# A change to a kernel

A Trainium2 kernel in Tile. Each change is traced through the code before it is run; then its result is given, and at the end why.

## The inputs

From the reference program:

~~~python
D_MODEL = 1024
BATCH = 1
SEQ = 256
DEPTH = 2
CHUNK = 64
N_MIXERS = 2
N_ATTN_LAYERS = (DEPTH + 1) // 2
N_REC_LAYERS = DEPTH // 2
N_HEADS = 16
HEAD_DIM = D_MODEL // N_HEADS
LEFT_CHUNKS = 8
BAND_CHUNKS = LEFT_CHUNKS + 1
BAND = BAND_CHUNKS * CHUNK
MAX_REL_DIST = 128
N_REL = 2 * MAX_REL_DIST + 1
NEG_INF = -1e30
D_RNN = D_MODEL
N_RG_BLOCKS = 8
RG_BLOCK = D_RNN // N_RG_BLOCKS
CONV_WIDTH = 4
RG_C = 8.0
D_FF = 4 * D_MODEL
RMS_EPS = 1e-6
DEPTH_2 = 1
HEAD_DIM_2 = 64
ATTN_WIDTH = D_MODEL // 2
N_ATTN_HEADS = ATTN_WIDTH // HEAD_DIM_2
N_KV_HEADS = 2
KV_WIDTH = N_KV_HEADS * HEAD_DIM_2
WINDOW = 128
BLOCK = 128
ROPE_THETA = 500000.0
ROTARY_DIM = HEAD_DIM_2 // 4
POOL_WINDOWS = (2, 4, 8, 16)
N_POOL_GROUPS = len(POOL_WINDOWS)
POOL_WIDTH = D_MODEL // 2
POOL_GROUP_WIDTH = POOL_WIDTH // N_POOL_GROUPS
MIX_WIDTH = ATTN_WIDTH + POOL_WIDTH
IN_WIDTH = ATTN_WIDTH + 2 * KV_WIDTH + POOL_WIDTH
D_FF_2 = 2816
EPS = 1e-6
_drawn_inputs = setup_inputs
def setup_inputs(seed=0):
    out = dict(first_inputs(seed))
    for name, value in second_inputs(seed + 1).items():
        if name != "x":
            out[name + "_2"] = value
    return out
def setup_inputs(seed=0):
    import zlib
    import numpy as np
    out = dict(_drawn_inputs(seed))
    spreads = {}
    factors = {'rec_b_ga': 28.226,
     'rec_b_gx': 8.0,
     'rec_b_o': 4.418,
     'sink_logits_2': 30.501,
     'ffn2_norm_2': 3.067}
    for name, (base, spread) in spreads.items():
        noise = np.random.default_rng([zlib.crc32(name.encode()), seed]).standard_normal(out[name].shape)
        drawn = base * np.exp(spread * noise) if base else spread * noise
        out[name] = jnp.asarray(drawn.astype(out[name].dtype))
    for name, factor in factors.items():
        out[name] = (out[name] * factor).astype(out[name].dtype)
    return out
~~~

## The kernel

This version passes the check below. Parts that the changes do not touch are left out, as marked.

~~~python
from collections import deque
from contextlib import ExitStack, contextmanager, nullcontext
import concourse.bass as bass
import concourse.tile as tile
from concourse import mybir
from concourse._compat import with_exitstack
from concourse.masks import make_identity
F32 = mybir.dt.float32
F32R = mybir.dt.float32r
AF = mybir.ActivationFunctionType
ALU = mybir.AluOpType
P = 128
T = 256
D = 1024
KD = D // P
EPS = 1e-6
NEG = -1e30
MOST = 3.0e38
NFF = 32
NFF2 = 22
URGENT = 1000
WHOLE = slice(0, 512)
HALVES = slice(0, 256), slice(256, 512)
AHEAD = 3
AFTER = ((3, 4), (4, 6))
TAIL = 5
T_N = (5, 6)
PARKED = {4: 0, 8: 1, 12: 2, 20: 3}
C_BIN, C_CW, C_CB, C_BGA, C_BGX, C_AP, C_PS = 0, 16, 48, 56, 64, 72, 80
N_COL = 84
R_MIX0, R_MLP0, R_MIX1, R_MLP1, R_FIN, R_FFN1, R_MIX2, R_FFN2, R_FIN2, R_BO = range(10)
def flat(ap):
    return ap.rearrange("p t n -> p (t n)")
def blk(x, n):
    return x[:, n * T : (n + 1) * T]
def run(gen):
    for _ in gen:
        pass
def weave(gen, n, side, late=0):
    done = 0
    for i, _ in enumerate(gen):
        upto = min(len(side), max(i + 1 - late, 0) * len(side) // n)
        while done < upto:
            side[done]()
            done += 1
    for f in side[done:]:
        f()
def rest():
    pass
class Core:
    def __init__(self, ctx, tc, a):
        self.tc = tc
        self.nc = nc = tc.nc
        self.a = a
        def pool(name, bufs, **kw):
            return ctx.enter_context(tc.tile_pool(name=name, bufs=bufs, **kw))
        self.const = pool("const", 1)
        self.raw = pool("raw", 4)
# ... lines 59 to 67 left out
        self.ps = pool("ps", 8, space=bass.MemoryType.PSUM)
        self.ident = self.const.tile([P, P], F32, name="ident")
        make_identity(nc, self.ident)
        self.mhalf = self.const.tile([P, 1], F32, name="mhalf")
        nc.vector.memset(self.mhalf, -0.5)
        self.h = [self.const.tile([P, D], F32, name=f"h{t}") for t in range(2)]
        self.plan, self.at, self.loaded, self.fetched = [], {}, 0, 0
        self.high, self.low, self.held, self.hold = {}, {}, deque(), False
        self.side, self.step = deque(), 0
        self.primed, self.home, self.limit, self.gate = [], {}, None, None
    def psum(self, name):
        return self.ps.tile([P, 512], F32, tag="ps", name=name)
    def slot(self, name):
        return self.big.tile([P, 2048], F32, tag="big", name=name)
    def split(self, hi, lo, src):
        high = self.nc.scalar.activation(hi, src, AF.Copy).ins
        return high, self.rest(lo, src, hi)
    def rest(self, lo, src, hi):
        return self.nc.vector.tensor_tensor(
            out=lo, in0=src, in1=hi.bitcast(F32), op=ALU.subtract
        ).ins
    def planned(self, name, src, n=1024):
        for i in range(src.shape[0]):
            self.at[name, i] = len(self.plan)
            self.plan.append((name, i, src[i], n))
    def load(self, upto):
        while self.loaded < min(len(self.plan), upto, self.limit or upto):
            nm, j, src, n = self.plan[self.loaded]
            if (nm, j) in self.high:
                self.loaded += 1
                continue
            self.fetch(self.loaded + 1)
            raw = self.home.pop((nm, j))
            hi = self.wh.tile([P, 1024], F32R, tag="wh", name=f"wh_{nm}_{j}")
            self.nc.scalar.activation(hi[:, :n], raw[:, :n], AF.Copy)
            self.high[nm, j] = hi
            self.held.append((nm, j, n, raw, hi))
            if not self.hold:
                self.lows()
            self.loaded += 1
    def park(self, name, i):
        src = self.plan[self.at[name, i]][2]
        raw = self.raw.tile([P, 1024], F32, tag="raw", name=f"raw_{name}_{i}")
        self.fed = self.nc.sync.dma_start(raw, src).ins
        both = self.big.tile([P, 2048], F32R, tag="big", name=f"wp_{name}_{i}")
        hi, lo = both[:, :1024], both[:, 1024:]
        self.split(hi, lo, raw)
        self.high[name, i], self.low[name, i] = hi, lo
    def fetch(self, upto):
        for i in range(max(self.loaded, self.fetched), upto):
            nm, j, src, n = self.plan[i]
            raw = self.raw.tile([P, 1024], F32, tag="raw", name=f"raw_{nm}_{j}")
            self.fed = self.nc.sync.dma_start(raw[:, :n], src).ins
            self.home[nm, j] = raw
            self.fetched = i + 1
    def lows(self, n=None):
        while self.held and n != 0:
            n = n and n - 1
            nm, j, n, raw, hi = self.held.popleft()
            lo = self.wl.tile([P, 1024], F32R, tag="wl", name=f"wl_{nm}_{j}")
            self.rest(lo[:, :n], raw[:, :n], hi[:, :n])
            self.low[nm, j] = lo
    def weights(self, name, i, low=False):
        self.load(self.at[name, i] + (1 if self.hold else 1 + AHEAD))
        if low and (name, i) not in self.low:
            self.lows()
        return (self.low if low else self.high)[name, i]
    def approach(self, name, i):
        self.end = self.at[name, i] + 1
        while self.end < len(self.plan) and self.plan[self.end][:2] in self.high:
            self.end += 1
        self.fetch(self.end + 2)
        with self.tc.issue_after(self.gate) if self.gate is not None else nullcontext():
            self.load(self.end + 2)
        self.hold, self.gate = True, None
    def nearer(self, n):
        with self.tc.issue_after(self.squared):
            self.load(self.end + n)
    def release(self):
        if self.hold:
            self.hold = False
            with self.behind():
                self.lows()
    @contextmanager
    def behind(self):
        with self.tc.issue_after(self.turned[0]), self.tc.issue_after(self.turned[1]):
            yield
    def urgent(self):
        return self.tc.high_priority(offset=URGENT)
    def first(self, f):
        with self.urgent():
            f()
    def prime(self, func, after=None):
        o = self.sm.tile([P, 1], F32, tag="prime", name=f"prime_{len(self.primed)}")
        self.primed.append(func)
        with self.tc.issue_after(after) if after is not None else nullcontext():
            self.nc.scalar.activation(o, self.mhalf, func)
    def gain(self, row, name):
        t = self.gb.tile([P, D], F32, tag="gb", name=name)
        with self.tc.issue_after(self.fed):
            self.nc.sync.dma_start(t, self.a["rows"][row : row + 1, :].to_broadcast([P, D]))
        return [t[:, n * 512 : (n + 1) * 512] for n in range(2)]
    def spread(self, row, name):
        nc = self.nc
        one = self.const.tile([1, P], F32, name="one")
        nc.vector.memset(one, 1.0)
        t = self.gb.tile([P, D], F32, tag="gb", name=f"row_{name}")
        nc.sync.dma_start(t[0:1, :], self.a["rows"][row : row + 1, :])
        out = []
        for n in range(2):
            out.append(self.psum(f"{name}_{n}"))
            nc.tensor.matmul(out[n], one, t[0:1, n * 512 : (n + 1) * 512], start=True, stop=True)
        return out
    def b_gen(self, xt, blocks, evac, fill=0, mid=(), late=(3, 4), whole=None):
        nc = self.nc
        def high(ps, chunk, fb, j, t=None):
            hi = self.weights(chunk[0], 2 * chunk[1] + j).rearrange("p (k n) -> p k n", n=256)
            for kk in range(4):
                k = 4 * j + kk
                if t is None:
                    o, x = ps, xt[:, k].rearrange("p t s n -> p (t s n)")
                else:
                    o, x = ps[:, t * T : (t + 1) * T], xt[:, k, t].rearrange("p s n -> p (s n)")
                nc.tensor.matmul(
                    o, hi[:, kk, fb * P : (fb + 1) * P], x, start=k == 0 and t != 1, stop=False
                )
        def low(ps, chunk, fb, j):
            lo = self.weights(chunk[0], 2 * chunk[1] + j, True).rearrange("p (k n) -> p k n", n=256)
            o = ps.rearrange("p (t s n) -> p t s n", t=2, s=2)[:, :, 0, :]
            for kk in range(4):
                k = 4 * j + kk
                nc.tensor.matmul(
                    o, lo[:, kk, fb * P : (fb + 1) * P], xt[:, k, :, 0, :], start=False, stop=k == KD - 1
                )
        def summed(ps, chunk, fb, j):
            hi, lo = (
                self.weights(chunk[0], 2 * chunk[1] + j, low).rearrange("p (k n) -> p k n", n=256)
                for low in (False, True)
            )
            for kk in range(4):
                k = 4 * j + kk
                for w, part in ((hi, 0), (hi, 1), (lo, 0)):
                    nc.tensor.matmul(
                        ps, w[:, kk, fb * P : (fb + 1) * P], xt[:, k, :, part, :],
                        start=k == 0 and w is hi and not part, stop=k == KD - 1 and w is lo,
                    )
        def done(chunk, fb, ps):
            evac(chunk[0], chunk[2] + fb, ps.rearrange("p (t s n) -> p t s n", t=2, s=2))
        mid = list(mid)
        first = [(c, fb) for c in blocks[:fill] for fb in range(2)]
        acc = []
        for i, (c, fb) in enumerate(first):
# ... lines 220 to 233 left out
        for i, ((c, fb), ps) in enumerate(zip(first, acc)):
# ... lines 235 to 266 left out
    def join(self, out, ps, name, bias=None, scale=1.0):
        nc = self.nc
        tb = self.tmp.tile([P, 2, P], F32, tag="tb", name=f"tb_{name}")
        if bias is None:
            nc.scalar.activation(tb, ps[:, :, 1, :], AF.Copy, scale=scale)
        else:
            nc.scalar.activation(tb, ps[:, :, 1, :], AF.Identity, bias=bias)
        if scale == 1.0:
            nc.vector.tensor_tensor(out=out, in0=ps[:, :, 0, :], in1=tb, op=ALU.add)
        else:
            nc.vector.scalar_tensor_tensor(
                out=out, in0=ps[:, :, 0, :], scalar=scale, in1=tb, op0=ALU.mult, op1=ALU.add
            )
    def stationary(self, name, src):
        parts = {}
        def chunk(i):
            if i not in parts:
                hl = [
                    self.lhs.tile([P, 512], F32R, tag=f"l{s}", name=f"l{s}_{name}_{i}") for s in range(2)
                ]
                with self.urgent():
                    self.split(hl[0], hl[1], src(i))
                parts[i] = hl
            return parts[i]
        def lhs(k, t, s):
            return chunk(k // 2)[s][:, (k % 2) * T + t * P : (k % 2) * T + (t + 1) * P]
        return lhs
    def a_gen(self, name, nk, lhs, evac, head=0, mid=(), tail=4, hook=(), late=0, half=False):
        nc = self.nc
        acc = {}
        def bank(t, n):
            if (t, n) not in acc:
                acc[t, n] = self.psum(f"a_{name}_{t}{n}")
            return acc[t, n]
        def high(k, t, n, part):
            w = self.weights(name, k)[:, n * 512 : (n + 1) * 512]
            nc.tensor.matmul(bank(t, n), lhs(k, t, part), w, start=k == 0 and not part, stop=False)
        def low(k, t, n):
            w = self.weights(name, k, True)[:, n * 512 : (n + 1) * 512]
            nc.tensor.matmul(bank(t, n), lhs(k, t, 0), w, start=False, stop=k == nk - 1)
        def mm(k, t, n):
            high(k, t, n, 0)
            high(k, t, n, 1)
            low(k, t, n)
        mid, hook = list(mid), list(hook)
        for t in range(2 if head else 0):
            for k in range(head):
                for part in range(2):
                    for n in range(2):
                        high(k, t, n, part)
                for n in range(2 if k else 0):
                    low(k - 1, t, n)
                if t == 0 and k >= head - 2 and mid:
                    mid.pop(0)()
                yield
            for n in range(2):
                low(head - 1, t, n)
        for f in mid:
            f()
        for k in range(head, nk - tail):
            for t in range(2):
                for n in range(2):
                    mm(k, t, n)
                yield
        normed = bool(hook)
        if normed:
            self.approach(name, nk - 1)
        for t in range(2):
            for n in range(2):
                for i, k in enumerate(range(nk - tail, nk)):
                    mm(k, t, n)
                    if t == 1 and n == 1 and i >= late and hook:
                        hook.pop(0)()
                        if not hook:
                            with self.urgent(), self.behind():
                                evac(1, 0, bank(1, 0), WHOLE)
                    if k == nk - 1 and not (hook and t and not n):
                        with self.urgent():
                            for cc in HALVES if half and t and n else (WHOLE,):
                                evac(t, n, bank(t, n)[:, cc], cc)
                        if normed:
                            self.nearer(AFTER[t][n])
                    yield
    def later(self, delay, f):
        self.side.append((self.step + delay, f))
    def stepped(self, gen):
        for _ in gen:
            self.step += 1
            while self.side and self.side[0][0] <= self.step:
                self.side.popleft()[1]()
            yield
    def flush(self):
        while self.side:
            self.side.popleft()[1]()
class Norm:
    def __init__(self, c, row, name, scale=None, spread=False):
        self.c, self.name, self.scale = c, name, scale
        self.g = (c.spread if spread else c.gain)(row, f"g_{name}")
        self.sums, self.hn = {}, {}
        self.x = None
    def evac(self, t, n, ps, cc=WHOLE):
        c, nc = self.c, self.c.nc
        h = self.part(c.h[t], n, cc)
        if self.scale is None:
            nc.vector.tensor_tensor(out=h, in0=ps, in1=h, op=ALU.add)
        else:
            nc.vector.scalar_tensor_tensor(
                out=h, in0=ps, scalar=self.scale, in1=h, op0=ALU.mult, op1=ALU.add
            )
        self.stat(t, n, cc)
        if n == 1 and cc.stop == 512:
            self.finish(t)
    def part(self, x, n, cc=WHOLE):
        return x[:, n * 512 + cc.start : n * 512 + cc.stop]
    def token(self, t):
        if t not in self.hn:
            self.hn[t] = self.c.tok.tile([P, D], F32, tag="hn", name=f"hn_{self.name}{t}")
        return self.hn[t]
    def stat(self, t, n, cc=WHOLE):
        self.square(t, self.part(self.c.h[t], n, cc), self.part(self.token(t), n, cc))
    def square(self, t, x, junk, i=0):
        c = self.c
        parts = self.sums.setdefault((t, i), [])
        ss = c.sm.tile([P, 1], F32, tag=f"ss{i}", name=f"ss{i}_{self.name}{t}_{len(parts)}", bufs=6)
        c.squared = c.nc.scalar.activation(
            junk, x, AF.Square, scale=1.0 / 32.0, accum_out=ss
        ).ins
        parts.append(ss)
    def sum(self, t, i=0, least=EPS):
        c = self.c
        parts = self.sums.pop((t, i))
        v = c.sm.tile([P, 1], F32, tag=f"v{i}", name=f"v{i}_{self.name}{t}")
        c.nc.vector.scalar_tensor_tensor(
            out=v, in0=parts[0], scalar=least, in1=parts[1], op0=ALU.add, op1=ALU.add
        )
        for ss in parts[2:]:
            c.nc.vector.tensor_tensor(out=v, in0=v, in1=ss, op=ALU.add)
        return v
    def power(self, v, name):
        r = self.c.sm.tile([P, 1], F32, tag="r", name=f"r_{name}")
        self.c.nc.gpsimd.tensor_tensor(out=r, in0=v, in1=self.c.mhalf, op=ALU.pow)
        return r
    def finish(self, t):
        r = self.power(self.sum(t), f"{self.name}{t}")
        for n in range(2):
            self.c.nc.vector.scalar_tensor_tensor(
                out=self.part(self.hn[t], n), in0=self.part(self.c.h[t], n), scalar=r, in1=self.g[n],
                op0=ALU.mult, op1=ALU.mult,
            )
    def turned(self, t):
        def half(n):
            c = self.c
            if self.x is None:
                self.x = c.xt.tile([P, KD, 2, 2, P], F32R, tag="xt", name=f"xt_{self.name}")
            ps = c.psum(f"tr_{self.name}{t}_{n}")
            for i in range(4):
                c.nc.tensor.transpose(
                    ps[:, i * P : (i + 1) * P], self.hn[t][:, n * 512 + i * P : n * 512 + (i + 1) * P],
                    c.ident,
                )
            k = slice(4 * n, 4 * n + 4)
            with c.urgent():
                c.turned = c.split(
                    self.x[:, k, t, 0, :], self.x[:, k, t, 1, :], ps.rearrange("p (k n) -> p k n", n=P)
                )
        return [lambda: half(0), lambda: half(1)]
class Norm2(Norm):
    def __init__(self, c, row, row2, name):
        super().__init__(c, row, name)
        self.g2 = c.gain(row2, f"g2_{name}")
        self.r = {}
    def evac(self, t, n, ps, cc=WHOLE):
        c, nc = self.c, self.c.nc
        h, hn = (self.part(x, n, cc) for x in (c.h[t], self.token(t)))
        nc.vector.tensor_tensor(out=hn, in0=ps, in1=h, op=ALU.add)
        nc.vector.tensor_tensor(out=h, in0=hn, in1=self.g[n][:, cc], op=ALU.mult)
        for i, src in enumerate((hn, h)):
            junk = c.tmp.tile([P, 512], F32, tag="s", name=f"junk{i}_{self.name}{t}{n}{cc.start}", bufs=4)
            self.square(t, src, junk[:, cc], i)
        if n == 1 and cc.stop == 512:
            self.finish(t)
    def finish(self, t):
        c, nc = self.c, self.c.nc
        v, u = self.sum(t), self.sum(t, 1, 0.0)
        w = c.sm.tile([P, 1], F32, tag="w", name=f"w_{self.name}{t}")
        nc.vector.scalar_tensor_tensor(out=w, in0=v, scalar=EPS, in1=u, op0=ALU.mult, op1=ALU.add)
        r12 = self.power(w, f"{self.name}{t}_2")
        self.r[t] = self.power(v, f"{self.name}{t}")
        for n in range(2):
            nc.vector.scalar_tensor_tensor(
                out=self.part(self.hn[t], n), in0=self.part(c.h[t], n), scalar=r12, in1=self.g2[n],
                op0=ALU.mult, op1=ALU.mult,
            )
    def turned(self, t):
        first, second = super().turned(t)
        def after():
            second()
            with self.c.behind():
                for u in range(2):
                    self.c.nc.scalar.activation(self.c.h[u], self.c.h[u], AF.Copy, scale=self.r[u])
        return [first, after if t else second]
class Last(Norm):
    def __init__(self, c, row, name, out, scale):
        super().__init__(c, row, name, scale)
        self.out = out
    def stat(self, t, n, cc=WHOLE):
        c, nc = self.c, self.c.nc
        h = self.part(c.h[t], n, cc)
        junk = c.tmp.tile([P, 512], F32, tag="s", name=f"junk_{self.name}{t}{n}{cc.start}", bufs=4)
        if t and n and cc.start:
            parts = self.sums[t, 0]
            ss = c.sm.tile([P, 1], F32, tag="ss0", name=f"ss0_{self.name}_last", bufs=6)
# ... lines 479 to 487 left out
    def gained(self, t, n):
        self.c.nc.vector.tensor_tensor(
            out=self.part(self.token(t), n), in0=self.part(self.c.h[t], n), in1=self.g[n], op=ALU.mult
        )
    def finish(self, t):
        nc = self.c.nc
        r = self.power(self.sum(t), f"{self.name}{t}")
        if t:
            self.gained(t, 1)
        for n in (1, 0):
            hn = self.part(self.hn[t], n)
            if n:
                nc.vector.tensor_scalar_mul(hn, hn, r)
            else:
                nc.scalar.activation(hn, hn, AF.Copy, scale=r)
            nc.sync.dma_start(self.out[0, t * P : (t + 1) * P, n * 512 : (n + 1) * 512], hn)
@with_exitstack
def forward(ctx: ExitStack, tc, a, out):
    nc = tc.nc
    c = Core(ctx, tc, a)
    ctx.enter_context(tc.manual_schedule(engines={mybir.EngineType.PE}))
    def fetch(t):
        for n in range(2):
            cc = slice(n * 512, (n + 1) * 512)
            nc.sync.dma_start(c.h[t][:, cc], a["x"][0, t * P : (t + 1) * P, cc])
    norm = Norm(c, R_MIX0, "mix0", spread=True)
    fetch(0)
    c.planned("v", a["w_v"])
    with c.urgent():
        for n in range(2):
            norm.stat(0, n)
        norm.finish(0)
    c.hold = True
    c.load(1)
    for i, f in enumerate(norm.turned(0)):
        f()
        with c.behind():
            if not i:
                c.lows()
            else:
                c.hold = False
            c.load(2 + i)
            if not i:
                fetch(1)
    with c.urgent(), c.behind():
        for n in range(2):
            norm.stat(1, n)
# ... lines 535 to 539 left out
    def mlp_plan(i):
        c.planned(f"m{i}", a["w_m1"][i])
        c.planned(f"n{i}", a["w_m2"][i])
    def ffn_plan(i):
        for j in range(NFF2 // 2):
            c.planned(f"g{i}_{j}", a[f"w_g{i}"][2 * j : 2 * j + 2])
            c.planned(f"u{i}_{j}", a[f"w_u{i}"][2 * j : 2 * j + 2])
        c.planned(f"d{i}", a[f"w_d{i}"])
# ... lines 548 to 552 left out
    for half in range(2):
        c.planned(f"i{half}", a["w_qkv2"][4 * half : 4 * half + 4], 768)
        c.planned(f"p{half}", a["w_pc"][2 * half : 2 * half + 2])
    c.planned("mo", a["w_mo"])
    ffn_plan(2)
    cols = c.const.tile([P, N_COL], F32, name="cols")
    norm = attention(c, norm, cols)
    norm = mlp(c, 0, norm, lambda: Norm(c, R_MIX1, "mix1"))
    norm = recurrent(c, norm, cols)
    norm = mlp(c, 1, norm, lambda: Norm2(c, R_FIN, R_FFN1, "ffn1"))
    norm = ffn(c, 1, norm, lambda: Norm(c, R_MIX2, "mix2", 0.5))
    norm = mixer(c, norm, cols)
    ffn(c, 2, norm, lambda: Last(c, R_FIN2, "fin2", out, 0.5))
def attention(c, norm, cols):
    nc, a = c.nc, c.a
    xt = norm.x
    vt = c.slot("vt")
    def evac_v(t, n, ps, cc):
        nc.scalar.activation(vt[:, t * D + n * 512 : t * D + (n + 1) * 512], ps, AF.Copy)
    run(c.a_gen(
        "v", KD, lambda k, t, s: xt[:, k, t, s, :], evac_v, head=5, mid=norm.turned(1), tail=3,
    ))
    qt, kt, ot = c.slot("qt"), c.slot("kt"), c.slot("ot")
    bias = [c.slot(f"bias{i}") for i in range(2)]
    for i in range(2):
        nc.sync.dma_start(bias[i], a["bias"][i])
        nc.gpsimd.memset(bias[i].rearrange("p (h u) -> p h u", u=T)[0:64, :, 192:256], NEG)
    def evac(name, f, ps):
        dst = blk(qt if name[0] == "q" else kt, f)
        with c.urgent():
            c.join(
                dst.rearrange("p (t n) -> p t n", n=P), ps, f"{name}_{f}",
                scale=0.125 if name[0] == "q" else 1.0,
            )
    state = {}
    def scores(f):
        ps = [c.psum(f"s_{f}_{e}") for e in range(2)]
        for t in (1, 0):
            for e in range(2):
                p0 = e * 64
                q, k = blk(qt, f)[p0 : p0 + 64, :], blk(kt, f)[p0 : p0 + 64, :]
                nc.tensor.matmul(
                    ps[e][:, t * 128 : t * 256 + 128], q[:, t * 128 : (t + 1) * 128],
                    k[:, 0 : (t + 1) * 128], start=True, stop=True,
                )
        for e in range(2):
            hd = 2 * f + e
            b = blk(bias[hd // 8], hd % 8)
            s = c.tmp.tile([P, 512], F32, tag="s", name=f"sc_{hd}", bufs=4)
            nm, sums, rc = (c.sm.tile([P, 2], F32, tag=f"a{i}", name=f"a{i}_{hd}") for i in range(3))
            parts = ((0, slice(0, 128), b[:, 128:256]), (1, slice(128, 384), b))
            for t, cc, bb in parts:
                nc.vector.tensor_tensor_reduce(
                    out=s[:, cc], in0=ps[e][:, cc], in1=bb, scale=-1.0, scalar=MOST,
                    op0=ALU.add, op1=ALU.min, accum_out=nm[:, t : t + 1],
                )
            for t, cc, bb in parts:
                nc.scalar.activation(
                    s[:, cc], s[:, cc], AF.Exp, bias=nm[:, t : t + 1], scale=-1.0,
                    accum_out=sums[:, t : t + 1],
                )
            nc.vector.reciprocal(out=rc, in_=sums)
            for t, cc, bb in parts:
                nc.vector.tensor_scalar_mul(s[:, cc], s[:, cc], rc[:, t : t + 1])
            state["s", hd] = s
    def turn(hd):
        s = state.pop(("s", hd))
        pp = c.psum(f"pt_{hd}")
        for i in range(3):
            cc = slice(i * P, (i + 1) * P)
            nc.tensor.transpose(pp[:, cc], s[:, cc], c.ident)
        pt = c.tmp.tile([P, 512], F32, tag="pt", name=f"pts_{hd}", bufs=2)
        c.last = c.gate = nc.scalar.activation(pt[:, 0:384], pp[:, 0:384], AF.Copy).ins
        state["pt", hd] = pt
    def apply(f):
        oc = c.psum(f"o_{f}")
        for t in range(2):
            for e in range(2):
                hd = 2 * f + e
                pt = state["pt", hd]
                nc.tensor.matmul(
                    oc[e * 64 : (e + 1) * 64, t * 128 : 256], vt[:, t * D + hd * 64 : t * D + (hd + 1) * 64],
                    pt[:, t * 256 : t * 128 + 256], start=t == 0, stop=t == 1,
                )
        nc.scalar.activation(blk(ot, f), oc[:, 0:256], AF.Copy)
    def pairs(first, last):
        side = []
        for i in range(first, last):
            if i < 8:
                side.append(lambda i=i: scores(i))
            else:
                side.append(rest)
            if 0 <= i - 2 < 8:
                side.append(lambda i=i: apply(i - 2))
            if 0 <= i - 1 < 8:
                side.append(lambda i=i: turn(2 * i - 2))
                side.append(lambda i=i: turn(2 * i - 1))
        return [lambda f=f: c.first(f) for f in side]
    for j in range(4):
        gen = c.b_gen(xt, [(f"q{j}", 0, 2 * j), (f"k{j}", 0, 2 * j)], evac)
        weave(gen, 8, pairs(2 * j - 2, 2 * j) if j else [], late=1)
        if not j:
            nc.sync.dma_start(cols, a["cols"])
            decay(c, cols)
    norm = Norm(c, R_MLP0, "mlp0")
    gen = c.a_gen(
        "ao", KD, c.stationary("ao", lambda i: ot[:, i * 512 : (i + 1) * 512]), norm.evac,
        hook=norm.turned(0),
    )
    weave(gen, 7, pairs(6, 10))
    return norm
def mlp(c, layer, norm, following):
    nc = c.nc
    z = [c.slot(f"z{layer}_{i}") for i in range(NFF // 8)]
    c.prime((AF.Sigmoid, AF.Silu)[layer], c.last)
    def evac(name, f, ps):
        s = c.tmp.tile([P, 2, P], F32, tag="e0", name=f"s_m{layer}_{f}")
        c.join(s, ps, f"m{layer}_{f}")
        nc.vector.scalar_tensor_tensor(
            out=blk(z[f // 8], f % 8), in0=flat(s), scalar=0.0, in1=flat(s), op0=ALU.max, op1=ALU.mult
        )
    blocks = [(f"m{layer}", i, 2 * i) for i in range(NFF // 2)]
    run(c.b_gen(norm.x, blocks, evac, fill=3, mid=norm.turned(1)))
    norm = following()
    lhs = c.stationary(f"n{layer}", lambda i: z[i // 4][:, (i % 4) * 512 : (i % 4 + 1) * 512])
    gen = c.a_gen(f"n{layer}", NFF, lhs, norm.evac, hook=norm.turned(0), late=1 if layer else 0, tail=T_N[layer])
    for step, _ in enumerate(gen):
        if not layer and step % 2 and step // 2 in PARKED:
            c.park("r", PARKED[step // 2])
    return norm
def decay(c, cols):
    nc = c.nc
    p = cols[:, C_AP : C_AP + 8]
    ab, e, z, z2, poly, coef = (c.const.tile([P, 8], F32, name=f"sp{i}") for i in range(6))
    nc.scalar.activation(ab, p, AF.Abs)
    nc.scalar.activation(e, ab, AF.Exp, scale=-1.0)
    nc.vector.tensor_scalar_add(z, e, 2.0)
    nc.vector.reciprocal(out=z, in_=z)
    nc.vector.tensor_tensor(out=z, in0=z, in1=e, op=ALU.mult)
    nc.vector.tensor_tensor(out=z2, in0=z, in1=z, op=ALU.mult)
    nc.vector.memset(poly, 1.0 / 19.0)
    for n in range(17, 0, -2):
        nc.vector.tensor_tensor(out=poly, in0=poly, in1=z2, op=ALU.mult)
        nc.vector.tensor_scalar_add(poly, poly, 1.0 / n)
    nc.vector.tensor_tensor(out=poly, in0=poly, in1=z, op=ALU.mult)
    nc.vector.tensor_scalar(out=ab, in0=p, scalar1=-1.0, scalar2=0.0, op0=ALU.mult, op1=ALU.max)
    nc.vector.scalar_tensor_tensor(out=poly, in0=poly, scalar=2.0, in1=ab, op0=ALU.mult, op1=ALU.add)
    nc.vector.tensor_scalar_mul(coef, poly, -8.0)
    nc.vector.tensor_scalar_mul(e, poly, -4.0)
    c.coef, c.halved = coef, e
def recurrent(c, norm, cols):
# ... lines 704 to 706 left out
    bo = c.gain(R_BO, "b_o")
    last = {}
    def col(i, n):
        return cols[:, i + n : i + n + 1]
    def act(out, in_, func, after=None, **kw):
        if after is None:
            last[func] = nc.scalar.activation(out, in_, func, **kw).ins
        else:
            with c.tc.issue_after(last[after]):
                last[func] = nc.scalar.activation(out, in_, func, **kw).ins
    def gates(n):
        for i, (dst, cb) in enumerate(((rr, C_BGA), (ig, C_BGX))):
            gp = c.psum(f"g{i}_{n}")
            w = gw[:, (i * 8 + n) * P : (i * 8 + n + 1) * P]
            nc.tensor.matmul(gp[:, 0:T], w, blk(xc, n), start=True, stop=True)
            act(blk(dst, n), gp[:, 0:T], AF.Sigmoid, bias=col(cb, n))
        act(blk(th, n), blk(rr, n), AF.Tanh, scale=c.halved[:, n : n + 1])
        nc.gpsimd.tensor_tensor(out=blk(ig, n), in0=blk(ig, n), in1=blk(xc, n), op=ALU.mult)
        if n == 7:
            scans()
    def scans():
        for n in range(4):
            q = slice(n * 512, (n + 1) * 512)
            act(th[:, q], th[:, q], AF.Sqrt, after=AF.Tanh, scale=-1.0)
            nc.vector.tensor_tensor(out=ig[:, q], in0=ig[:, q], in1=th[:, q], op=ALU.mult)
        for n in range(8):
            act(blk(rr, n), blk(rr, n), AF.Exp, after=AF.Sqrt, scale=c.coef[:, n : n + 1])
            if n % 2:
                q = slice((n - 1) * T, (n + 1) * T)
# ... lines 736 to 740 left out
    def evac(name, n, ps):
        if n >= 8:
            nc.scalar.activation(blk(yy, n - 8), ps, AF.Identity, bias=col(C_BIN, n))
            return
        xp = c.tmp.tile([P, 3 + T], F32, tag="e0", name=f"xp_{n}")
        nc.gpsimd.memset(xp[:, 0:3], 0.0)
        if n >= 6:
            nc.scalar.activation(xp[:, 3:], ps, AF.Identity, bias=col(C_BIN, n))
        else:
            c.join(xp[:, 3:].rearrange("p (t n) -> p t n", n=P), ps, f"x{n}", bias=col(C_BIN, n))
        x = blk(xc, n)
        nc.scalar.activation(x, xp[:, 0:T], AF.Identity, scale=col(C_CW, n), bias=col(C_CB, n))
        for tap in range(1, 4):
            nc.vector.scalar_tensor_tensor(
                out=x, in0=xp[:, tap : tap + T], scalar=col(C_CW + 8 * tap, n), in1=x,
                op0=ALU.mult, op1=ALU.add,
            )
        c.later((8, 8, 8, 8, 6, 6, 3, 3)[n], lambda: c.first(lambda: gates(n)))
# ... lines 759 to 775 left out
def ffn(c, which, norm, following):
# ... lines 777 to 779 left out
    def evac(name, f, ps):
        s = c.tmp.tile([P, 2, P], F32, tag="e0", name=f"s_{name}_{f}")
        c.join(s, ps, f"{name}_{f}")
        if name[0] == "g":
            gates[f] = c.tmp.tile([P, 512], F32, tag="pt", name=f"sg_{name}_{f}", bufs=2)[:, 0:T]
            c.last = nc.scalar.activation(gates[f], flat(s), AF.Silu).ins
        else:
            nc.vector.tensor_tensor(
                out=blk(z[f // 8], f % 8), in0=flat(s), in1=gates.pop(f), op=ALU.mult
            )
    blocks = [(f"{gu}{which}_{i}", 0, 2 * i) for i in range(NFF2 // 2) for gu in "gu"]
    run(c.b_gen(norm.x, blocks, evac, fill=3, mid=norm.turned(1), late=(4, 4) if which == 1 else (3, 4)))
    norm = following()
    if which == 1:
        c.prime(AF.Exp, c.last)
    lhs = c.stationary(f"d{which}", lambda i: z[i // 4][:, (i % 4) * 512 : (i % 4 + 1) * 512])
    hook = [] if isinstance(norm, Last) else norm.turned(0)
    run(c.a_gen(f"d{which}", NFF2, lhs, norm.evac, hook=hook, tail=TAIL if hook else 4, half=not hook))
    return norm
def mixer(c, norm, cols):
    nc, a = c.nc, c.a
    xt = norm.x
    rope = c.const.tile([P, 2, 2, 16], F32, name="rope")
    nc.sync.dma_start(rope, a["rope"])
    sink = c.const.tile([P, 8], F32, name="sink")
    nc.sync.dma_start(sink, a["sink"][0:1, :].to_broadcast([P, 8]))
    less = c.const.tile([P, 8], F32, name="less")
    with c.tc.issue_after(c.squared):
        nc.vector.tensor_scalar_mul(less, sink, -1.0)
    pm, pools, mix, ro, rot = (c.slot(f"mix{i}") for i in range(5))
    nc.sync.dma_start(pm, a["pm"])
    nc.sync.dma_start(pools[:, 1024:1536], a["pw"])
    pt, pw = pools[:, 0:1024], pools[:, 1024:1536]
    qr, kr, vt = ro[:, 0:1024], ro[:, 1024:1280], ro[:, 1280:1536]
    mask = pools[:, 1536:2048].rearrange("p (t n) -> p t n", n=T)
# ... lines 815 to 823 left out
    acc = {}
    def qkv(k, t, low=None, ns=(0, 1)):
        for n in ns:
            cc = slice(512 * n, 512 + 256 * n)
            if (t, n) not in acc:
                acc[t, n] = c.psum(f"qk_{t}{n}")
            product(acc[t, n][:, : cc.stop - cc.start], k, t, (f"i{k // 4}", k % 4, cc), low)
    def pooled(k, t, low=None):
        if (t, 2) not in acc:
            acc[t, 2] = c.psum(f"pc_{t}")
        cc = slice((k % 2) * 512, (k % 2 + 1) * 512)
        product(acc[t, 2], k, t, (f"p{k // 4}", k % 4 // 2, cc), low)
    def product(o, k, t, piece, low):
        name, i, cc = piece
        if not low:
            hi = c.weights(name, i)[:, cc]
            nc.tensor.matmul(o, xt[:, k, t, 0, :], hi, start=k == 0, stop=False)
            nc.tensor.matmul(o, xt[:, k, t, 1, :], hi, start=False, stop=False)
        if low is not False:
            lo = c.weights(name, i, True)[:, cc]
            nc.tensor.matmul(o, xt[:, k, t, 0, :], lo, start=False, stop=k == KD - 1)
    def rotate(t):
        qk = acc[t, 0], acc[t, 1]
        tq = rot[:, t * 640 : (t + 1) * 640].rearrange("p (h d) -> p h d", d=64)
        nc.scalar.activation(
            tq[:, 0:8, :].rearrange("p (j g) d -> p g j d", g=2),
            qk[0].rearrange("p (g j d) -> p g j d", g=2, d=64), AF.Copy, scale=0.125,
        )
        c.rotated = nc.scalar.activation(flat(tq[:, 8:10, :]), qk[1][:, 0:128], AF.Copy).ins
        nc.vector.tensor_copy(vt[:, t * P : (t + 1) * P], qk[1][:, 128:256])
        cos = rope[:, t, 0:1, :].to_broadcast([P, 10, 16])
        sa = c.tmp.tile([P, 10, 16], F32, tag="ra", name=f"ra_{t}", bufs=1)
        sb = c.tmp.tile([P, 10, 16], F32, tag="rb", name=f"rb_{t}", bufs=1)
        nc.vector.tensor_tensor(out=sa, in0=tq[:, :, 0:16], in1=cos, op=ALU.mult)
        for o, i in ((0, 8), (8, 0)):
            nc.vector.tensor_tensor(
                out=sb[:, :, o : o + 8], in0=tq[:, :, i : i + 8],
                in1=rope[:, t, 1:2, o : o + 8].to_broadcast([P, 10, 8]), op=ALU.mult,
            )
        nc.vector.tensor_tensor(out=tq[:, :, 0:16], in0=sa, in1=sb, op=ALU.add)
        return tq
    def turn_qk(t, tq):
        ps, pk = c.psum(f"qt2_{t}"), c.psum(f"kt2_{t}")
        nc.tensor.transpose(pk[:, 0:P], flat(tq[:, 8:10, :]), c.ident)
        for j in range(4):
            nc.tensor.transpose(
                ps[:, j * P : (j + 1) * P], flat(tq[:, 2 * j : 2 * j + 2, :]), c.ident
            )
        nc.vector.tensor_copy(kr[:, t * P : (t + 1) * P], pk[:, 0:P])
        return nc.vector.tensor_copy(
            qr.rearrange("p (j s) -> p j s", s=T)[:, :, t * P : (t + 1) * P],
            ps.rearrange("p (j n) -> p j n", n=P),
        ).ins
    mid = norm.turned(1)
    for t in range(2):
        for k in range(4):
            qkv(k, t, False)
        for k in range(4):
            pooled(k, t, False)
            if t == 0 and k < 2:
                mid.pop(0)()
    c.release()
    for t in range(2):
        for k in range(4):
            qkv(k, t, True)
            pooled(k, t, True)
    c.limit = c.at["mo", 0]
    tq, turned = [], []
    for t in range(2):
        for n in range(2):
            for k in range(4, 8):
                qkv(k, t, ns=(n,))
        with c.urgent():
            tq.append(rotate(t))
    c.load(c.limit)
    c.fetch(c.limit + 4)
    for t in range(2):
        with c.urgent():
            turned.append(turn_qk(t, tq[t]))
        for k in range(4, 8):
            pooled(k, t)
        with c.urgent():
            nc.scalar.activation(pt[:, t * 512 : (t + 1) * 512], acc[t, 2], AF.Copy)
    c.limit, c.hold = None, True
    with c.tc.issue_after(c.rotated):
        c.load(c.at["mo", 0] + 4)
    c.hold = False
    with c.tc.issue_after(turned[1]):
        c.lows(2)
    def pool_gen():
        dd = {}
        def mean(g):
            ps = c.psum(f"pd_{g}")
            for t, out, start, stop in (
                (1, slice(120, T), True, False), (0, slice(120, 136), False, True), (0, slice(0, 120), True, True),
            ):
                nc.tensor.matmul(
                    ps[:, out], pt[:, t * 512 + g * P : t * 512 + (g + 1) * P],
                    blk(pm, g * 2 + t)[:, out], start=start, stop=stop,
                )
            dd[g] = c.tmp.tile([P, T], F32, tag="e0", name=f"pdd_{g}")
            with c.urgent():
                nc.vector.tensor_copy(dd[g], ps[:, 0:T])
        def mixed(g):
            py = c.psum(f"py_{g}")
            nc.tensor.matmul(py[:, 0:T], pw[:, g * P : (g + 1) * P], dd.pop(g), start=True, stop=True)
            nc.scalar.activation(
                blk(mix, 4 + g), py[:, 0:T], AF.Copy, scale=cols[:, C_PS + g : C_PS + g + 1]
            )
        for g in range(5):
            if g < 4:
                mean(g)
            if g:
                mixed(g - 1)
            yield
    state = {}
    def scores(j):
        ps = [c.psum(f"s2_{j}_{e}") for e in range(2)]
        for t in range(2):
            for e in range(2):
                q, k = blk(qr, j)[e * 64 : (e + 1) * 64, :], kr[e * 64 : (e + 1) * 64, :]
                nc.tensor.matmul(
                    ps[e][:, t * T : (t + 1) * T], q[:, t * P : (t + 1) * P], k, start=True, stop=True
                )
        for e in range(2):
            hd = j + 4 * e
            s = c.tmp.tile([P, 2, T], F32, tag="s", name=f"s2s_{hd}", bufs=4)
            nm, sums, es, rc = (
                c.sm.tile([P, 2], F32, tag=f"a{i}", name=f"m{i}_{hd}") for i in range(4)
            )
            for t in range(2):
                nc.vector.tensor_tensor_reduce(
                    out=s[:, t, :], in0=ps[e][:, t * T : (t + 1) * T], in1=mask[:, t, :], scale=-1.0,
                    scalar=less[:, hd : hd + 1], op0=ALU.add, op1=ALU.min, accum_out=nm[:, t : t + 1],
                )
            for t in range(2):
                nc.scalar.activation(
                    s[:, t, :], s[:, t, :], AF.Exp, bias=nm[:, t : t + 1], scale=-1.0,
                    accum_out=sums[:, t : t + 1],
                )
            nc.scalar.activation(es, nm, AF.Exp, bias=sink[:, hd : hd + 1])
            nc.vector.tensor_tensor(out=rc, in0=sums, in1=es, op=ALU.add)
            nc.vector.reciprocal(out=rc, in_=rc)
            for t in range(2):
                nc.vector.tensor_scalar_mul(s[:, t, :], s[:, t, :], rc[:, t : t + 1])
            state["s", hd] = s
    def turn(hd):
        s = state.pop(("s", hd))
        pp = c.psum(f"p2_{hd}")
        for kt in range(2):
            for t in range(2):
                nc.tensor.transpose(
                    pp[:, (2 * kt + t) * P : (2 * kt + t + 1) * P], s[:, t, kt * P : (kt + 1) * P], c.ident
                )
        pts = c.tmp.tile([P, 2, T], F32, tag="pt", name=f"pt2_{hd}", bufs=2)
        c.last = c.gate = nc.scalar.activation(pts, pp.rearrange("p (t n) -> p t n", n=T), AF.Copy).ins
        state["pt", hd] = pts
    def apply(j):
        oc = c.psum(f"o2_{j}")
        for kt in range(2):
            for e in range(2):
                nc.tensor.matmul(
                    oc[e * 64 : (e + 1) * 64, 0:T], vt[:, kt * P + e * 64 : kt * P + (e + 1) * 64],
                    state["pt", j + 4 * e][:, kt, :], start=kt == 0, stop=kt == 1,
                )
        nc.scalar.activation(blk(mix, j), oc[:, 0:T], AF.Copy)
    c.first(lambda: scores(0))
    c.lows()
    side = [lambda: scores(1), rest, rest, rest, rest, rest]
    for i in range(4):
        side += [lambda i=i: turn(i), lambda i=i: turn(i + 4)]
        side += [lambda i=i: scores(i + 2)] if i < 2 else [rest]
        side += [lambda i=i: apply(i)]
    norm = Norm(c, R_FFN2, "ffn2")
    lhs = c.stationary("mo", lambda i: mix[:, (i + 2) % 4 * 512 : ((i + 2) % 4 + 1) * 512])
    def both():
        yield from pool_gen()
        yield from c.a_gen("mo", KD, lhs, norm.evac, hook=norm.turned(0))
    weave(both(), 12, [lambda f=f: c.first(f) for f in side])
    c.prime(AF.Silu, c.last)
    return norm
def pool_matrix():
    import numpy as np
    m = np.zeros((4, T, T), np.float32)
    for gi, w in enumerate((2, 4, 8, 16)):
        half = w // 2
        for t in range(T):
            for lo, hi in ((t - half, t + half - 1), (t - half + 1, t + half)):
                lo, hi = max(lo, 0), min(hi + 1, T)
                m[gi, lo:hi, t] += np.float32(0.5) / np.float32(hi - lo)
            m[gi, t, t] -= 1
    return m
def rope_tables():
    import numpy as np
    f = np.float32
    inv = f(500000.0) ** (-np.arange(0, 16, 2, dtype=f) / f(16))
    ang = np.arange(T, dtype=f)[:, None] * inv.astype(f)[None, :]
    cos, sin = np.cos(ang).astype(f), np.sin(ang).astype(f)
    both = np.stack([np.concatenate([cos, cos], 1), np.concatenate([-sin, sin], 1)], 1)
    return both.reshape(2, P, 2, 16).transpose(1, 0, 2, 3)
def toeplitz(rel):
    import numpy as np
    b = np.concatenate([np.repeat(rel[:, 256:257], 127, axis=1), rel[:, :0:-1]], axis=1)
    w = np.lib.stride_tricks.sliding_window_view(b, T, axis=1)[:, ::-1]
    return w.reshape(2, 8, P, T).transpose(0, 2, 1, 3).reshape(2, P, 2048)
def laid_out(i):
    import numpy as np
    def stationary(w):
        f = w.shape[1]
        v = w.reshape(2, 4, P, f // 256, 256).transpose(3, 0, 2, 1, 4)
        return v.reshape(f // 128, P, 1024)
    def moving(w):
        return w.reshape(-1, P, w.shape[1])
    def feat(v):
        return v.reshape(-1, P).T
# ... lines 1039 to 1042 left out
    out = {
        "x": i["x"],
        "rows": np.concatenate([
            i["norm_mix"][0:1], i["norm_mlp"][0:1], i["norm_mix"][1:2], i["norm_mlp"][1:2],
            i["norm_final"][None], i["ffn1_norm_2"], i["mix_norm_2"], i["ffn2_norm_2"],
            i["final_norm_2"][None], i["rec_b_o"],
        ]),
        "cols": np.concatenate(
            [feat(i["rec_b_in"][0])]
            + [feat(i["rec_conv_w"][0, j]) for j in range(4)]
            + [feat(i["rec_conv_b"][0]), i["rec_b_ga"][0].T, i["rec_b_gx"][0].T]
            + [feat(i["rec_a_param"][0]), feat(i["pool_scale_2"][0])], axis=1,
        ),
        "bias": toeplitz(i["attn_rel_bias"][0]),
        "w_qk": stationary(qkv[:, :2048]),
        "w_v": moving(qkv[:, 2048:]),
# ... lines 1059 to 1069 left out
        ])),
        "sink": i["sink_logits_2"],
        "pw": i["pool_w_2"][0].transpose(1, 0, 2).reshape(P, 512),
        "pm": pool_matrix().reshape(4, 2, P, T).transpose(2, 0, 1, 3).reshape(P, 2048),
# ... lines 1074 to 1080 left out
def kernel(**inputs):
    import numpy as np
    import concourse.bacc as bacc
    from concourse.bass_utils import run_bass_kernel_spmd
    nc = bacc.Bacc("TRN2", target_bir_lowering=False, num_devices=1)
    arrays, aps = {}, {}
    for name, v in laid_out({k: np.asarray(v) for k, v in inputs.items()}).items():
        arrays[f"in_{name}_dram"] = v
        aps[name] = nc.dram_tensor(
            f"in_{name}_dram", v.shape, mybir.dt.from_np(v.dtype), kind="ExternalInput"
        ).ap()
    out = nc.dram_tensor("out_0_dram", (1, T, D), F32, kind="ExternalOutput").ap()
# ... lines 1093 to 1097 left out
~~~

## The check

Each version is built for the chip and then run in the instruction-level simulator with its race detector on. The run must end, and the outputs must be finite and agree with the reference within bounds. A version can fail by a data race, a semaphore race, a deadlock, NaN or inf, wrong values, a read of memory that it has not written, or a refusal by the build. The simulator fills memory that was never written with NaN and refuses most reads of bytes that still belong to an earlier tile. Tile gives a tile its slot at its first write; tiles of one tag take their slots in the order in which the code first writes them, while other ready work may be reordered; a deadlock over slots is found when the kernel is built.

## Change 1, to the kernel above

~~~diff
--- before.py
+++ after.py
@@ -36,10 +36,10 @@
 def run(gen):
     for _ in gen:
         pass
-def weave(gen, n, side, late=0):
+def weave(gen, n, side):
     done = 0
     for i, _ in enumerate(gen):
-        upto = min(len(side), max(i + 1 - late, 0) * len(side) // n)
+        upto = min(len(side), (i + 1) * len(side) // n)
         while done < upto:
             side[done]()
             done += 1
@@ -129,8 +129,8 @@
             self.low[nm, j] = lo
     def weights(self, name, i, low=False):
         self.load(self.at[name, i] + (1 if self.hold else 1 + AHEAD))
-        if low and (name, i) not in self.low:
-            self.lows()
+        while low and (name, i) not in self.low:
+            self.lows(1)
         return (self.low if low else self.high)[name, i]
     def approach(self, name, i):
         self.end = self.at[name, i] + 1
@@ -579,11 +579,9 @@
         nc.gpsimd.memset(bias[i].rearrange("p (h u) -> p h u", u=T)[0:64, :, 192:256], NEG)
     def evac(name, f, ps):
         dst = blk(qt if name[0] == "q" else kt, f)
-        with c.urgent():
-            c.join(
-                dst.rearrange("p (t n) -> p t n", n=P), ps, f"{name}_{f}",
-                scale=0.125 if name[0] == "q" else 1.0,
-            )
+        c.join(
+            dst.rearrange("p (t n) -> p t n", n=P), ps, f"{name}_{f}", scale=0.125 if name[0] == "q" else 1.0
+        )
     state = {}
     def scores(f):
         ps = [c.psum(f"s_{f}_{e}") for e in range(2)]
@@ -622,7 +620,7 @@
             cc = slice(i * P, (i + 1) * P)
             nc.tensor.transpose(pp[:, cc], s[:, cc], c.ident)
         pt = c.tmp.tile([P, 512], F32, tag="pt", name=f"pts_{hd}", bufs=2)
-        c.last = c.gate = nc.scalar.activation(pt[:, 0:384], pp[:, 0:384], AF.Copy).ins
+        c.last = nc.scalar.activation(pt[:, 0:384], pp[:, 0:384], AF.Copy).ins
         state["pt", hd] = pt
     def apply(f):
         oc = c.psum(f"o_{f}")
@@ -650,7 +648,7 @@
         return [lambda f=f: c.first(f) for f in side]
     for j in range(4):
         gen = c.b_gen(xt, [(f"q{j}", 0, 2 * j), (f"k{j}", 0, 2 * j)], evac)
-        weave(gen, 8, pairs(2 * j - 2, 2 * j) if j else [], late=1)
+        weave(gen, 8, pairs(2 * j - 2, 2 * j) if j else [])
         if not j:
             nc.sync.dma_start(cols, a["cols"])
             decay(c, cols)
@@ -860,7 +858,7 @@
                 out=sb[:, :, o : o + 8], in0=tq[:, :, i : i + 8],
                 in1=rope[:, t, 1:2, o : o + 8].to_broadcast([P, 10, 8]), op=ALU.mult,
             )
-        nc.vector.tensor_tensor(out=tq[:, :, 0:16], in0=sa, in1=sb, op=ALU.add)
+        c.spun = nc.vector.tensor_tensor(out=tq[:, :, 0:16], in0=sa, in1=sb, op=ALU.add).ins
         return tq
     def turn_qk(t, tq):
         ps, pk = c.psum(f"qt2_{t}"), c.psum(f"kt2_{t}")
@@ -907,7 +905,8 @@
     c.limit, c.hold = None, True
     with c.tc.issue_after(c.rotated):
         c.load(c.at["mo", 0] + 4)
-    c.hold = False
+    with c.tc.issue_after(c.spun):
+        c.lows(1)
     with c.tc.issue_after(turned[1]):
         c.lows(2)
     def pool_gen():
@@ -927,9 +926,10 @@
         def mixed(g):
             py = c.psum(f"py_{g}")
             nc.tensor.matmul(py[:, 0:T], pw[:, g * P : (g + 1) * P], dd.pop(g), start=True, stop=True)
-            nc.scalar.activation(
-                blk(mix, 4 + g), py[:, 0:T], AF.Copy, scale=cols[:, C_PS + g : C_PS + g + 1]
-            )
+            with c.urgent():
+                nc.scalar.activation(
+                    blk(mix, 4 + g), py[:, 0:T], AF.Copy, scale=cols[:, C_PS + g : C_PS + g + 1]
+                )
         for g in range(5):
             if g < 4:
                 mean(g)
@@ -961,7 +961,7 @@
                     s[:, t, :], s[:, t, :], AF.Exp, bias=nm[:, t : t + 1], scale=-1.0,
                     accum_out=sums[:, t : t + 1],
                 )
-            nc.scalar.activation(es, nm, AF.Exp, bias=sink[:, hd : hd + 1])
+            c.weighed = nc.scalar.activation(es, nm, AF.Exp, bias=sink[:, hd : hd + 1]).ins
             nc.vector.tensor_tensor(out=rc, in0=sums, in1=es, op=ALU.add)
             nc.vector.reciprocal(out=rc, in_=rc)
             for t in range(2):
@@ -988,18 +988,35 @@
                 )
         nc.scalar.activation(blk(mix, j), oc[:, 0:T], AF.Copy)
     c.first(lambda: scores(0))
-    c.lows()
-    side = [lambda: scores(1), rest, rest, rest, rest, rest]
-    for i in range(4):
-        side += [lambda i=i: turn(i), lambda i=i: turn(i + 4)]
-        side += [lambda i=i: scores(i + 2)] if i < 2 else [rest]
-        side += [lambda i=i: apply(i)]
+    at = c.at["mo", 0]
+    def more(n):
+        c.fetch(at + n)
+        with c.tc.issue_after(c.weighed):
+            c.load(at + n)
+    first = c.first
+    after = (
+        lambda: first(lambda: scores(1)),
+        rest,
+        rest,
+        lambda: first(lambda: turn(0)),
+        lambda: more(5),
+        lambda: (first(lambda: turn(4)), c.lows(1)),
+        lambda: (first(lambda: (scores(2), apply(0))), more(6)),
+        lambda: first(lambda: turn(1)),
+        lambda: (first(lambda: (turn(5), scores(3))), more(7)),
+        lambda: (first(lambda: (apply(1), turn(2))), c.lows(1)),
+        lambda: (first(lambda: turn(6)), more(8)),
+        lambda: (first(lambda: (apply(2), turn(3))), c.lows(1)),
+        lambda: (first(lambda: (turn(7), apply(3))), c.lows()),
+    )
     norm = Norm(c, R_FFN2, "ffn2")
     lhs = c.stationary("mo", lambda i: mix[:, (i + 2) % 4 * 512 : ((i + 2) % 4 + 1) * 512])
     def both():
         yield from pool_gen()
         yield from c.a_gen("mo", KD, lhs, norm.evac, hook=norm.turned(0))
-    weave(both(), 12, [lambda f=f: c.first(f) for f in side])
+    for i, _ in enumerate(both()):
+        if i < len(after):
+            after[i]()
     c.prime(AF.Silu, c.last)
     return norm
 def pool_matrix():
~~~

### Trace

1. The hunks, in order.
   - `weave` loses `late`; side work starts one step earlier.
   - `weights`: `if low ...: self.lows()` becomes `while low ...: self.lows(1)` (tag `wl`).
   - The attention `evac` join loses `urgent()` (tag `tb`, slots `qt`, `kt`).
   - Attention `turn` no longer sets `c.gate`.
   - The q/k `weave` call drops `late=1`.
   - `rotate` records `c.spun`, a DVE instruction.
   - After the load of four `mo` pieces, `c.hold = False` goes and `lows(1)` behind `c.spun` comes in (tags `raw`, `wh`, `wl`).
   - `mixed` becomes urgent.
   - `scores` records `c.weighed`, an ACT instruction.
   - The mixer's `side` list becomes `after`, 13 entries, with `more(n)` doing fetch and load.

2. `weave` without `late`. For j=1, `pairs(0, 2)` gives scores(0), scores(1), turn(0), turn(1): four items over 8 steps. Step i=1 runs scores(0), which reads blocks 0 of `qt` and `kt`. The whole j=0 generator has been consumed by then, so its evacuations come earlier in the code. For j=3, `pairs(4, 6)` reads blocks 4 and 5, written in j=2. The data dependences order these reads, whatever the priority of the join. This closes.

3. Missing gate. `approach` has `if self.gate is not None else nullcontext()`, so "ao" simply loads without that edge. The mixer's `turn` still assigns `c.gate` before "mo" approaches. No name is read unset.

4. How many does `lows(1)` pop? The loop does `n = n and n - 1`, then `nm, j, n, raw, hi = self.held.popleft()`, which overwrites n with the piece width, 1024 or 768. The count is therefore lost and every call empties `held`. In `weights`, the `while` could spin only if `held` were empty and the piece absent; `load` has just put each new piece in `held`, and parked ones have their low part. No spin follows.

5. `c.load(at + 4)` with hold true puts mo 0..3 in `held`, using 4 `raw` tiles. `lows(1)` behind `c.spun` emits all four low parts; `lows(2)` then finds nothing. `c.spun` comes from `rotate(1)` and exists. The `wl` slots come free by `qkv` and `pooled` matmuls placed earlier in PE order. Those matmuls wait on nothing made from these low parts.

6. The `after` list by hand. `pool_gen` yields 5 times (i=0..4), then `a_gen` yields 8 times for k=0..3, t=0,1 (i=5..12).
   - i=0: scores(1); i=3: turn(0); i=4: more(5) fetches mo_4 into a raw slot freed by step 5.
   - i=5: turn(4), `lows` gives mo_4. i=6: scores(2), apply(0), more(6). i=7: turn(1). i=8: turn(5), scores(3), more(7).
   - i=9: apply(1), turn(2), `lows` gives mo_5 and mo_6. i=10: turn(6), more(8). i=11: apply(2), turn(3), `lows` gives mo_7. i=12: turn(7), apply(3).

7. Are the slots enough there? `s` has 4: scores(2) follows turn(0) and turn(4); scores(3) follows turn(1) and turn(5). `pt` has 2: apply(0) precedes turn(1), apply(1) precedes turn(2). PSUM has 8: `a_gen` keeps 4, and the others drain through ACT or DVE with no later PE work needed.

8. Is `mix` written before its read? k=0..3 read chunks from `(i + 2) % 4`, blocks 4..7, written by `mixed` by i=4. k=4..7 read blocks 0..3, from apply(0..3), the last at i=12, just before the tail. `c.weighed` is set by scores(0) before more(5). These close.

9. What does `hold` staying true alter? After i=12 the generator resumes at `self.approach("mo", 7)`, whose `self.load(self.end + 2)` loads two pieces of the next plan, g2_0 0 and 1. Formerly hold was false there, and `if not self.hold: self.lows()` gave both their low parts at once. Now both stay in `held` with their raw tiles.

10. The tail then calls `nearer(AFTER[t][n])`: 3, 4, and finally 6 at (1,1). So six pieces are held: g2_0 0,1, u2_0 0,1, g2_1 0,1. Formerly the held ones were pieces 2..5, four, exactly `pool("raw", 4)`. Now the raw tile of piece 4 needs piece 0's raw freed, and that needs piece 0's `rest`, emitted only by a later `lows`. The tail's own `weights("mo", k, True)` does not trigger it, since mo 4..7 already have low parts.

11. Does that wait close into a cycle? `release` runs `lows` inside `behind()`, so piece 0's `rest` follows the splits in `c.turned`. The splits need PE transposes, and PE runs in code order. In `b_gen` with `fill=3`, `first` holds three chunks times two, so i=4 uses chunk 2, which is pieces 4 and 5; `late=(3, 4)` names i=3 and i=4 for the two `mid` transposes. If the second transpose stands after the high products of i=4, the chain is: product of piece 4, raw slot, `rest` of piece 0, split, transpose, product of piece 4. That is a closed wait.

12. Lines 220 to 233 and 235 to 266, which place `mid` and `release`, are left out. Printed code elsewhere pops `mid` after the step's products (`a_gen`; the mixer after `pooled`) and releases once `mid` is done. Had `mid` or the release come before piece 4, the wait would only be slow.

13. Remaining places: urgent `mixed` changes priority only; `more` adds ACT edges to earlier score work, with no way back from mo_5..7. The Trainium skill's ScalarE page allows the pointer-operand scale and bias used there.

14. Weighing: values, reads and PSUM use close. The open fault is six held pieces against four `raw` slots after the lost `c.hold = False`. The forecast is a slot deadlock found at the build, held back by the unseen order in `b_gen`.

Verdict before the run: it deadlocks (chance of passing: 39 in 100).

### Result

The version deadlocked.

~~~text
DeadlockException: Deadlock detected!
Tile raw_g2_1_0_8181 (needed by I-8182, InstDMACopy from kernel.py::120) is waiting for a slot of tag 'raw' of pool 'raw' (bufs=4); all of that tag's slots are held by raw_g2_0_0_8068, raw_g2_0_1_8070, raw_u2_0_0_8100, raw_u2_0_1_8125.
If the tiles on a line above must be live at the same time, raise bufs= for their tag or give some of them another tag.
  line 1110, in kernel: with tile.TileContext(nc) as tc:
~~~

## Trying a fix

Steps 9 to 11 found it: `raw_g2_1_0` is piece 4 of the six, and the four holders are pieces 0 to 3 of tag `raw`. A repair must make `hold` false before `approach`; the last entry of `after` does so without disturbing `more`.

~~~diff
--- before.py
+++ after.py
@@ -1008,5 +1008,5 @@
         lambda: (first(lambda: turn(6)), more(8)),
         lambda: (first(lambda: (apply(2), turn(3))), c.lows(1)),
-        lambda: (first(lambda: (turn(7), apply(3))), c.lows()),
+        lambda: (first(lambda: (turn(7), apply(3))), c.release()),
     )
     norm = Norm(c, R_FFN2, "ffn2")
~~~

At i=12 `held` is already empty, so `release` only clears `hold`, and its edges from `c.turned` bind nothing. `approach` then emits both low parts of g2_0, and the tail holds four pieces on four `raw` slots, as before the change. The demand on `wh` and `wl` by `approach` returns to its passing order. Remaining risk is a second fault in the earlier `more` loads, whose `wh` and `wl` counts are not printed; the message got past them, so it weighs little. Chance of passing: 88 in 100.

The patched version passed the check.

The run confirms that clearing `hold` before `approach` removes the deadlock; the patched version was not run on a chip. The patch cures the fault and gives up nothing of the change. "must make `hold` false before `approach`" is too strong: emptying `held` after the loads in `approach` would also serve. Still to mend: in `lows`, the piece width overwrites the count `n`, so `lows(1)` and `lows(2)` empty `held`.

## Why change 1 failed

The rule that decides: once all slots of a tag are taken, a further tile of that tag can take one only when the last use (read or write) of a tile that holds one is done, so deferring that use keeps the slot. `self.rest` is the last reader of a raw tile. Before the change, `c.hold = False` let `approach` emit it for the first two pieces at once. Which left-out lines of `b_gen` close the wait is only likely.

On a chip. The build stops while the instructions are being ordered, so no program exists and nothing reaches a chip.

The trace in hindsight. The forecast was right, by the right cause. Steps 9 and 10 decided it and hold. Steps 11 and 12 rest on the left-out lines of `b_gen`; the first result settles that the wait closes, not by which chain. Step 5's `wl` slots rest on an unprinted size, and the patched version passes with them as they are. Step 4 is right that `lows(1)` empties `held`: the counts that the change passes have no effect, but draining sooner does not cause this deadlock, and the patched version passes with that slip still in it.

To carry over. When a change deletes or moves the reset of a flag that defers work, follow the flag to every later reader, and count the tiles whose last reader is now deferred against the `bufs` of their tag.
